# A change to a kernel

A Trainium2 kernel in Tile for eight cores. Each change is traced through the code before it is run; then its result is given, and at the end why.

## The inputs

From the reference program:

~~~python
D_MODEL = 1024
BATCH = 1
SEQ = 256
DEPTH = 2
D_MIX = D_MODEL
RG_WIDTH = D_MIX // 2
RG_BLOCKS = 8
RG_BLOCK = RG_WIDTH // RG_BLOCKS
CONV_W = 4
RG_C = 8.0
A_MIN = 0.9
A_MAX = 0.999
NSA_WIDTH = D_MIX - RG_WIDTH
HEAD_DIM = 64
N_HEADS = NSA_WIDTH // HEAD_DIM
N_KV = 2
HPG = N_HEADS // N_KV
KV_WIDTH = N_KV * HEAD_DIM
ROPE_DIM = HEAD_DIM // 4
ROPE_THETA = 500000.0
CMP_LEN = 32
CMP_STRIDE = 16
CMP_HIDDEN = 2 * HEAD_DIM
SEL_LEN = 64
SEL_TOPN = 16
WINDOW = 512
N_BRANCH = 3
Q_BLOCK = 128
EPS = 1e-6
NEG = -1e30
BIG = 1e30
N_IN = 2 * RG_WIDTH + 2 * NSA_WIDTH + 6 * KV_WIDTH + N_BRANCH * N_HEADS
kernel_name = "hybrid_rglru_nsa_parallel_heads"
_drawn_inputs = setup_float32
def setup_float32(seed: int = 0) -> dict:
    key = jax.random.key(0)
    ks = jax.random.split(key, 20)
    f32 = jnp.float32
    n = jax.random.normal
    a0 = jax.random.uniform(ks[10], (DEPTH, RG_WIDTH), f32, A_MIN, A_MAX)
    s0 = a0 ** (1.0 / RG_C)
    return {
        "x": n(ks[0], (BATCH, SEQ, D_MODEL), f32),
        "norm_g": 1.0 + 0.02 * n(ks[1], (DEPTH, D_MODEL), f32),
        "w_in": n(ks[2], (DEPTH, D_MODEL, N_IN), f32) * D_MODEL ** -0.5,
        "conv_w": n(ks[3], (DEPTH, CONV_W, RG_WIDTH), f32) * CONV_W ** -0.5,
        "conv_b": 0.01 * n(ks[4], (DEPTH, RG_WIDTH), f32),
        "rg_wr": n(ks[5], (DEPTH, RG_BLOCKS, RG_BLOCK, RG_BLOCK), f32) * RG_BLOCK ** -0.5,
        "rg_br": 0.01 * n(ks[6], (DEPTH, RG_WIDTH), f32),
        "rg_wi": n(ks[7], (DEPTH, RG_BLOCKS, RG_BLOCK, RG_BLOCK), f32) * RG_BLOCK ** -0.5,
        "rg_bi": 0.01 * n(ks[8], (DEPTH, RG_WIDTH), f32),
        "rg_lambda": jnp.log(s0) - jnp.log1p(-s0),
        "q_norm_g": 1.0 + 0.02 * n(ks[9], (DEPTH, HEAD_DIM), f32),
        "k_norm_g": 1.0 + 0.02 * n(ks[11], (DEPTH, N_BRANCH, HEAD_DIM), f32),
        "cmp_pe_k": 0.02 * n(ks[12], (DEPTH, CMP_LEN, HEAD_DIM), f32),
        "cmp_w1_k": n(ks[13], (DEPTH, CMP_LEN * HEAD_DIM, CMP_HIDDEN), f32) * (CMP_LEN * HEAD_DIM) ** -0.5,
        "cmp_w2_k": n(ks[14], (DEPTH, CMP_HIDDEN, HEAD_DIM), f32) * CMP_HIDDEN ** -0.5,
        "cmp_pe_v": 0.02 * n(ks[15], (DEPTH, CMP_LEN, HEAD_DIM), f32),
        "cmp_w1_v": n(ks[16], (DEPTH, CMP_LEN * HEAD_DIM, CMP_HIDDEN), f32) * (CMP_LEN * HEAD_DIM) ** -0.5,
        "cmp_w2_v": n(ks[17], (DEPTH, CMP_HIDDEN, HEAD_DIM), f32) * CMP_HIDDEN ** -0.5,
        "w_out": n(ks[18], (DEPTH, D_MIX, D_MODEL), f32) * D_MIX ** -0.5,
    }
def setup_float32(seed=0):
    import zlib
    import numpy as np
    out = dict(_drawn_inputs(seed))
    spreads = {}
    factors = {'norm_g': 5.013,
     'rg_br': 8.0,
     'rg_bi': 8.0,
     'q_norm_g': 8.0,
     'k_norm_g': 8.0,
     'cmp_pe_k': 8.0,
     'cmp_pe_v': 8.0,
     'conv_b': 2.727}
    for name, (base, spread) in spreads.items():
        noise = np.random.default_rng([zlib.crc32(name.encode()), seed]).standard_normal(out[name].shape)
        drawn = base * np.exp(spread * noise) if base else spread * noise
        out[name] = __import__('jax').numpy.asarray(drawn.astype(out[name].dtype))
    for name, factor in factors.items():
        out[name] = (out[name] * factor).astype(out[name].dtype)
    return out
def setup_inputs():
    return {k: jnp.asarray(v).astype(jnp.bfloat16) for k, v in setup_float32(0).items()}
~~~

## The kernel

This version passes the check below.

~~~python
import numpy as np
import ml_dtypes
import concourse.bass as bass
from concourse import mybir
BF = mybir.dt.bfloat16
F32 = mybir.dt.float32
F32R = mybir.dt.float32r
AF = mybir.ActivationFunctionType
ALU = mybir.AluOpType
AX = mybir.AxisListType
G8 = [list(range(8))]
EPS = 1e-6
CLAMP = -43.0
def input_shard_spec():
    return {}
def _tables():
    pos = np.arange(256, dtype=np.float64)
    inv = 500000.0 ** (-np.arange(8, dtype=np.float64) / 8)
    ch = np.arange(128) % 64
    def cs(p):
        c = np.ones((128, len(p)))
        s = np.zeros((128, len(p)))
        for i in range(128):
            if ch[i] < 16:
                a = p * inv[ch[i] % 8]
                c[i], s[i] = np.cos(a), np.sin(a)
        return c, s
    C, S = cs(pos)
    Cc, Sc = cs(np.arange(16) * 16.0 + 31.0)
    f = np.concatenate([C, Cc, S, Sc], axis=1)[:16].astype(np.float32)
    rot = np.zeros((128, 128))
    for m in range(128):
        if ch[m] < 8:
            rot[m + 8, m] = -1.0
        elif ch[m] < 16:
            rot[m - 8, m] = 1.0
    ident = np.eye(128)
    mask = np.where(np.arange(128)[None, :] <= np.arange(128)[:, None], 0.0, -1e30)
    t = np.arange(256)
    ce = np.arange(16) * 16 + 31
    cm = np.where(((ce[None, :] <= t[:, None]) | (t[:, None] < 31)) & (np.arange(16)[None, :] < 15), 0.0, -1e30)
    b = np.concatenate([ident, rot, mask, mask.T, cm[:128], cm[128:],
                        (t >= 31).astype(float).reshape(2, 128).T], axis=1).astype(ml_dtypes.bfloat16)
    return f, b, cm.T.astype(ml_dtypes.bfloat16)
def kernel(tc, ins, outs):
    nc = tc.nc
    out = outs[0]
    f_np, b_np, c_np = _tables()
    f_dr = nc.inline_tensor(f_np, name="tabf")
    b_dr = nc.inline_tensor(b_np, name="tabb")
    c_dr = nc.inline_tensor(c_np, name="tabc")
    sp, po, ve, sc, pe = nc.sync, nc.gpsimd, nc.vector, nc.scalar, nc.tensor
    pid = nc.partition_id()
    grp = pid // 4
    qtr = pid % 4
    from contextlib import ExitStack
    with ExitStack() as st:
        P = st.enter_context(tc.sbuf_pool(name="sb", bufs=1))
        PP = st.enter_context(tc.psum_pool(name="ps", bufs=7))
        PW = st.enter_context(tc.psum_pool(name="pw", bufs=1))
        cnt = [0]
        def sb(shape, dt, name):
            cnt[0] += 1
            return P.tile(shape, dt, name=f"{name}_{cnt[0]}")
        def ps(shape, name, dt=F32):
            cnt[0] += 1
            return PP.tile(shape, dt, name=f"{name}_{cnt[0]}", tag="ps")
        act = sc.activation
        sc.preload_act_table_set("natural_log_exp_and_others")
        def wsrc(l, lo, n):
            return ins["w_in"][l, :, bass.ds(lo, n)].rearrange("(k p) n -> p k n", p=128)
        dma = sp.dma_start
        def pair(l, name, lo, step):
            w = sb([128, 8, 128], BF, name)
            for a in range(2):
                LD.append(dma(out=w[:, :, a * 64:(a + 1) * 64], in_=wsrc(l, lo + a * step, 64)))
            return w
        LD = []
        x_nat = sb([128, 2, 1024], BF, "xnat")
        tb = sb([128, 546], BF, "tb")
        cmT_b = sb([16, 256], BF, "cmT")
        rowsg = sb([16, 128], BF, "rowsg")
        rowsa = sb([6, 128], BF, "rowsa")
        rows2 = sb([96, 128], BF, "rows2")
        lamr = sb([16, 64], BF, "lamr")
        cs_t = sb([128, 544], F32, "cs")
        pe_rows = sb([64, 128], BF, "perows")
        xown = sb([128, 2, 128], BF, "xown")
        wr_b = sb([64, 2, 2, 64], BF, "wrb")
        W = [dict(), dict()]
        for l in range(2):
            W[l]["w1"] = sb([128, 32, 64], BF, "w1bd")
            W[l]["w2"] = sb([64, 4, 128], BF, "w2")
        xsrc = ins["x"][0].rearrange("(t p) d -> p t d", p=128)
        dma(out=x_nat[:, :, 0:512], in_=xsrc[:, :, 0:512])
        dma(out=tb[:, 0:128], in_=b_dr[:, 0:128])
        dma(out=rowsg[:], in_=ins["norm_g"].rearrange("l (k p) -> (l k) p", p=128))
        dma(out=x_nat[:, :, 512:1024], in_=xsrc[:, :, 512:1024])
        po.memset(rows2[:], 0.0)
        po.memset(cs_t[:, 0:272], 1.0)
        po.memset(cs_t[:, 272:544], 0.0)
        po.dma_start(out=rows2[0:64, 0:64], in_=ins["conv_w"].rearrange("l k (b c) -> (l k b) c", c=64))
        for r0, a, n in [(64, 0, "conv_b"), (80, 0, "rg_bi"), (80, 1, "rg_br")]:
            po.dma_start(out=rows2[r0:r0 + 16, a * 64:a * 64 + 64], in_=ins[n].rearrange("l (b c) -> (l b) c", c=64))
        po.dma_start(out=lamr[:], in_=ins["rg_lambda"].rearrange("l (b c) -> (l b) c", c=64))
        wz = sb([128, 256], BF, "wz")
        ve.memset(wz[:], 0.0)
        epsb = sb([128, 1], F32, "epsb")
        ve.memset(epsb[:], EPS)
        oneb = sb([128, 1], F32, "oneb")
        ve.memset(oneb[:], 1.00000012)
        cr = sb([128, 512], F32R, "cr")
        id_r, blk_r, blkq_r, one_r = cr[:, 0:128], cr[:, 128:256], cr[:, 256:384], cr[:, 384:512]
        zx = sb([64, 260], F32R, "zx")
        vv = sb([128, 2, 2, 66], F32R, "vv")
        vc = sb([16, 66], F32R, "vc")
        hv = (slice(0, 64), slice(64, 128))
        qz = [sb([128, 256], F32R, "qz") for b in range(2)]
        chls = [sb([128, 3 - l, 256], BF, "ch") for l in range(2)]
        kc_t = sb([128, 16], F32R, "kct")
        Z0 = sb([128, 256], F32, "Z0")
        O1 = sb([128, 128], F32, "O1")
        ve.memset(Z0[:], 0.0)
        ve.memset(O1[:], 1.0)
        ve.tensor_copy(one_r, O1[:])
        ve.tensor_copy(cr[:, 128:384], Z0[:])
        ve.tensor_scalar(blk_r[0:64, 0:64], O1[0:64, 0:64], 1.0 / 64, None, op0=ALU.mult)
        ve.tensor_scalar(blk_r[64:128, 64:128], O1[64:128, 0:64], 1.0 / 64, None, op0=ALU.mult)
        ve.tensor_scalar(blkq_r[64:128], O1[64:128], 1.0 / 64, None, op0=ALU.mult)
        ve.tensor_copy(zx[:, 0:4], Z0[0:64, 0:4])
        ve.tensor_copy(kc_t[64:128], Z0[64:128, 0:16])
        for b in range(2):
            ve.tensor_copy(qz[b][hv[1 - b]], Z0[hv[1 - b]])
        ve.tensor_copy(vv[:, :, :, 64:66], O1[:, 0:8].rearrange("p (a b c) -> p a b c", a=2, b=2))
        ve.tensor_copy(vc[:, 64:66], O1[0:16, 0:2])
        ve.memset(rowsa[:], 0.0)
        ve.memset(W[0]["w1"][0:64, :, 32:64], 0.0)
        ve.memset(W[0]["w1"][64:128, :, 0:32], 0.0)
        po.memset(W[0]["w2"][:], 0.0)
        for l in range(2):
            po.memset(chls[l][:, 2 - l], 0.0)
        def load_w1(l):
            for a, n in enumerate(["cmp_w1_k", "cmp_w1_v"]):
                LD.append(dma(out=W[l]["w1"][a * 64:(a + 1) * 64, :, a * 32:(a + 1) * 32],
                              in_=ins[n][l, :, bass.ds(qtr * 32, 32)].rearrange("(j c) h -> c j h", c=64)))
        def load_w2(l):
            LD.append(dma(out=W[l]["w2"][0:32, :, 0:64], in_=ins["cmp_w2_k"][l].rearrange("(r p) c -> p r c", p=32)))
            LD.append(dma(out=W[l]["w2"][32:64, :, 64:128], in_=ins["cmp_w2_v"][l].rearrange("(r p) c -> p r c", p=32)))
        def load_gn(l):
            wg = sb([128, 8, 128], BF, "wg")
            for a, lo in enumerate((pid * 64 + 512, pid * 64 + 2304)):
                LD.append(dma(out=wg[:, :, a * 64:(a + 1) * 64], in_=wsrc(l, lo, 64)))
            W[l]["g"] = wg
            wn = sb([128, 8, 132], BF, "wn")
            for a in range(2):
                LD.append(dma(out=wn[:, :, a * 64:(a + 1) * 64], in_=wsrc(l, grp * 64 + 1920 + 256 * a, 64)))
            LD.append(dma(out=wn[:, :, 128:131], in_=wsrc(l, pid * 3 + 2816, 3)))
            W[l]["n"] = wn
        def load_o(l):
            src = ins["w_out"][l, :, bass.ds(pid * 128, 128)]
            wa = sb([64, 8, 128], BF, "wa")
            LD.append(dma(out=wa[:], in_=src[0:512].rearrange("(r p) n -> p r n", p=64)))
            wb = sb([128, 4, 128], BF, "wb")
            for a in range(4):
                LD.append(dma(out=wb[:, a], in_=src[512:1024].rearrange("(r a p) n -> a r p n", a=4, p=16)[a]))
            W[l]["o"] = (wa, wb)
        W[0]["kc"] = pair(0, "wkc", grp * 64 + 1536, 128)
        dma(out=pe_rows[:, 0:64], in_=ins["cmp_pe_k"].rearrange("l j c -> (l j) c"))
        dma(out=pe_rows[:, 64:128], in_=ins["cmp_pe_v"].rearrange("l j c -> (l j) c"))
        W[0]["xq"] = pair(0, "wxq", pid * 64, 1024)
        for a in range(2):
            dma(out=cs_t[a * 64:a * 64 + 16], in_=f_dr[:, :])
        dma(out=tb[:, 128:546], in_=b_dr[:, 128:546])
        dma(out=rowsa[0:2, 64:128], in_=ins["q_norm_g"][:, :])
        dma(out=rowsa[2:4], in_=ins["k_norm_g"][:, 1:3].rearrange("l a c -> l (a c)"))
        dma(out=rowsa[4:6, 0:64], in_=ins["k_norm_g"][:, 0])
        load_w1(0)
        W[0]["k"] = pair(0, "wk", grp * 64 + 1792, 256)
        load_gn(0)
        load_w2(0)
        dma(out=cmT_b[:], in_=c_dr[:, :])
        load_o(0)
        dma(out=xown[:], in_=ins["x"][0, :, bass.ds(pid * 128, 128)].rearrange("(t p) d -> p t d", p=128))
        for a, n in enumerate(["rg_wi", "rg_wr"]):
            po.dma_start(out=wr_b[:, :, a], in_=ins[n][:, bass.ds(pid, 1)].rearrange("l o c d -> c (l o) d"))
        def hold(lds, inst, why):
            for i in lds:
                tc.add_manual_dep(i.ins, inst.ins.name, mybir.DependencyInfo(mybir.DependencyClass.Sync, mybir.DependencyReason.DATA), reason=why)
        with tc.manual_schedule(engines={mybir.EngineType.PE, mybir.EngineType.Activation, mybir.EngineType.DVE}):
            C, Cc, S, Sc = cs_t[:, 0:256], cs_t[:, 256:272], cs_t[:, 272:528], cs_t[:, 528:544]
            ident_b, mask_b, maskT_b, cm_b = tb[:, 0:128], tb[:, 256:384], tb[:, 384:512], tb[:, 512:544]
            ve.tensor_copy(id_r, ident_b)
            def mm(o, a, b, first=False, last=False):
                return pe.matmul(o, a, b, start=first, stop=last, skip_group_check=True)
            pw = PW.tile([128, 256], F32, name="pw")
            def warm(n):
                for _ in range(n):
                    mm(pw[:], wz[:, 0:128], wz[:], True, True)
            ssq = sb([128, 2], F32, "ssq")
            ssh = sb([128, 2, 2], F32, "ssh")
            junk = sb([128, 512], BF, "junk")
            warm(13)
            rp = ps([128, 16], "rp", BF)
            pe.transpose(rp[:], rowsg[:], ident_b[0:16, 0:16])
            junk2 = sb([128, 512], F32, "junk2")
            def square(a, t, v):
                xx = x_nat[:, t, a * 512:(a + 1) * 512]
                if v:
                    ve.tensor_tensor_reduce(junk2[:], xx, xx, 1.0, 0.0, ALU.mult, ALU.add, ssh[:, a, t:t + 1])
                else:
                    act(junk[:], xx, AF.Square, accum_out=ssh[:, a, t:t + 1])
            colg = sb([128, 16], F32, "colg")
            ve.tensor_copy(colg[:], rp[:])
            square(0, 0, False)
            square(0, 1, True)
            xh = sb([128, 8, 256], BF, "xh")
            xl = sb([128, 8, 256], BF, "xl")
            for k in range(8):
                xp = ps([128, 256], "xp", BF)
                for t in range(2):
                    pe.transpose(xp[:, t * 128:(t + 1) * 128], x_nat[:, t, k * 128:(k + 1) * 128], ident_b)
                if k % 2:
                    warm(1)
                g = colg[:, k:k + 1]
                act(xh[:, k], xp[:], AF.Copy, scale=g)
                ve.scalar_tensor_tensor(xl[:, k], xp[:], g, xh[:, k], op0=ALU.mult, op1=ALU.subtract)
            square(1, 0, False)
            square(1, 1, False)
            cola = sb([128, 6], F32, "cola")
            cols = sb([128, 12], F32, "cols")
            sp8, sp16 = sb([128, 2], F32, "sp8"), sb([128, 2], F32, "sp16")
            gown = sb([128, 1], F32, "gown")
            lam, nab, lw, sp1 = lamr[:], sb([16, 64], F32, "nab"), sb([16, 128], F32R, "lw"), sb([16, 64], F32, "sp1")
            X = {}
            def lamA():
                ve.tensor_copy(lw[:, 0:64], Z0[0:16, 0:64])
                ve.tensor_scalar(sp1[:], lam, -1.0, 0.0, op0=ALU.mult, op1=ALU.max)
                ve.scalar_tensor_tensor(nab[:], lam, -1.0, lam, op0=ALU.mult, op1=ALU.min)
            def lamB():
                act(nab[:], nab[:], AF.Exp)
                act(nab[:], nab[:], AF.Ln, bias=1.0)
            def lamC():
                ve.tensor_tensor(lw[:, 64:128], sp1[:], nab[:], op=ALU.add)
            def trC():
                X["l"] = ps([128, 16], "setl")
                mm(X["l"][:], lw[:], id_r[0:16, 0:16], True, True)
            def lamD():
                for d, s in ((sp8, -8.0), (sp16, -16.0)):
                    ve.tensor_scalar(d[64:128], X["l"][64:128].rearrange("p (l b) -> p l b", b=8)[:, :, bass.ds(pid, 1)].rearrange("p l b -> p (l b)"), s, None, op0=ALU.mult)
            def trA():
                X["a"] = ps([128, 160], "seta", BF)
                pe.transpose(X["a"][:, 0:64], pe_rows[:], ident_b[0:64, 0:64])
                pe.transpose(X["a"][:, 64:160], rows2[:], ident_b[0:96, 0:96])
            def cpA():
                for l in range(2):
                    ve.tensor_copy(chls[l][:, 2 - l, 0:32], X["a"][:, 32 * l:32 * l + 32])
                ve.tensor_copy(cols[:], X["a"][:, 64:160].rearrange("p (a b) -> p a b", b=8)[:, :, bass.ds(pid, 1)].rearrange("p a b -> p (a b)"))
                ve.tensor_copy(gown[:], colg[:, bass.ds(pid + 8, 1)])
            def trB():
                X["b"] = ps([128, 6], "setb", BF)
                pe.transpose(X["b"][:], rowsa[:], ident_b[0:6, 0:6])
            def cpB():
                ve.tensor_copy(cola[:], X["b"][:])
            ir = tb[:, 0:256].rearrange("p (a n) -> p a n", a=2)
            def rope_consts(l, cola, e):
                T = {}
                gq = sb([128, 1], F32, "gq")
                T["k"] = sb([128, 2, 128], F32R, "kIR")
                T["q"] = sb([128, 2, 128], F32R, "qIR")
                e.tensor_scalar(T["k"][:], ir, cola[:, 2 + l:3 + l], None, op0=ALU.mult)
                e.tensor_scalar(gq[:], cola[:, l:l + 1], 0.125, None, op0=ALU.mult)
                e.tensor_scalar(T["q"][:].rearrange("p a (b n) -> p a b n", b=2), ir[:, :, 64:128].unsqueeze(2).broadcast_to([128, 2, 2, 64]),
                                gq[:], None, op0=ALU.mult)
                return T
            def cmp_consts(l, cola, T, e):
                T["c"] = sb([64, 2, 64], F32R, "cIR")
                e.tensor_scalar(T["c"][:], ir[0:64, :, 0:64], cola[0:64, 4 + l:5 + l], None, op0=ALU.mult)
            def rg_consts(l, cols, T, e):
                T["cd"] = sb([64, 4, 64], F32R, "cd")
                e.tensor_tensor(T["cd"][:], ident_b[0:64, 0:64].unsqueeze(1).broadcast_to([64, 4, 64]),
                                cols[0:64, 4 * l:4 * l + 4].unsqueeze(2).broadcast_to([64, 4, 64]), op=ALU.mult)
                T["wr"] = sb([64, 2, 64], F32R, "wrr")
                po.tensor_copy(T["wr"][:], wr_b[:, l])
            def gather(name, dst, src, pat="R p f -> S p R f", sizes=None):
                with tc.collective(replica_groups=G8, shared_outs=[dst], sems=1, stream=name) as cc:
                    (rs,) = cc.sems
                    inc = cc.remote_dma_broadcast_einops(dst, src, remote_sem=rs, repeat=pat, sizes=sizes)
                    cc.wait_inc(rs, inc, acquire=[dst])
            class L:
                pass
            def layer(l, xs, ssq, T):
                D = W[l]
                two = len(xs) == 2
                o = L()
                ops = {}
                def op(f):
                    ops[f.__name__] = f
                    return f
                def tile(name, shape, dt=F32):
                    t = sb(shape, dt, name)
                    setattr(o, name, t)
                    return t
                def ptile(name, shape):
                    t = ps(shape, name)
                    setattr(o, name, t)
                    return t
                def proj(pt, w, lo=0, hi=None, nx=len(xs)):
                    tot = 8 * nx
                    hi = tot if hi is None else hi
                    i0 = None
                    for n in range(lo, hi):
                        i = mm(pt, w[:, n % 8], xs[n // 8][:, n % 8], n == 0, n == tot - 1)
                        i0 = i0 or i
                    return i0
                ln_, rn, te = tile("ln", [128, 2]), tile("rn", [128, 2], F32R), tile("te", [128, 2], F32R)
                rnf = rn[:].bitcast(F32)
                @op
                def stats():
                    act(ln_[:], ssq[:], AF.Ln, scale=1.0 / 1024, bias=epsb[:])
                    act(rn[:], ln_[:], AF.Exp, scale=-0.5)
                @op
                def te_():
                    ve.tensor_scalar(te[:], ssq[:], EPS / 1024, EPS * EPS, op0=ALU.mult, op1=ALU.add)
                @op
                def pc():
                    ptile("pc", [128, 256])
                    o.first = proj(o.pc[:], D["kc"])
                @op
                def rb():
                    ptile("rb", [128, 256])
                    for t in range(2):
                        mm(o.rb[:, t * 128:(t + 1) * 128], rn[:, t:t + 1].broadcast_to([128, 128]), id_r, t == 0, True)
                @op
                def rstd():
                    act(tile("rstd", [128, 256])[:], o.rb[:], AF.Copy)
                chl = chls[l]
                ch, cl = chl[:, 0], chl[:, 1]
                @op
                def c32():
                    ve.tensor_tensor(tile("c32", [128, 256])[:], o.pc[:], o.rstd[:], op=ALU.mult)
                @op
                def chi():
                    if two:
                        act(ch, o.c32[:], AF.Copy)
                    else:
                        ve.tensor_tensor(ch, o.pc[:], o.rstd[:], op=ALU.mult)
                @op
                def clo():
                    ve.tensor_tensor(cl, o.c32[:], ch, op=ALU.subtract)
                @op
                def pk():
                    proj(ptile("pk", [128, 256])[:], D["k"])
                @op
                def px():
                    proj(ptile("px", [128, 256])[:], D["xq"])
                @op
                def pxa():
                    proj(ptile("px", [128, 256])[:], D["xq"], 0, 4 * len(xs))
                @op
                def pxb():
                    proj(o.px[:], D["xq"], 4 * len(xs))
                def head(i, n):
                    z = "pk" if i == 0 else "px"
                    sq, t1, t2, rk = (tile(m + n, [128, 256], d) for m, d in (("sq", F32R), ("t1", F32R), ("t2", F32R), ("rk", F32)))
                    def f_sq():
                        act(sq[:], getattr(o, z)[:], AF.Square)
                    def f_t1():
                        ve.tensor_tensor(t1[:], getattr(o, z)[:], C, op=ALU.mult)
                    def f_t2():
                        ve.tensor_tensor(t2[:], getattr(o, z)[:], S, op=ALU.mult)
                    def f_pm():
                        pm = ptile("pm" + n, [128, 256])
                        mm(pm[:], (blk_r, blkq_r)[i], sq[:], True)
                        for t in range(2):
                            mm(pm[:, t * 128:(t + 1) * 128], te[:, t:t + 1].broadcast_to([128, 128]), id_r, False, True)
                    def f_pr():
                        pr = ptile("pr" + n, [128, 256])
                        for a, tt in enumerate((t1, t2)):
                            mm(pr[:], T[n][:, a], tt[:], a == 0, a == 1)
                    def f_ln():
                        act(rk[:], getattr(o, "pm" + n)[:], AF.Ln)
                    def f_ex():
                        act(rk[:], rk[:], AF.Exp, scale=-0.5)
                    for m, f in (("sq", f_sq), ("t1", f_t1), ("t2", f_t2), ("pm", f_pm), ("pr", f_pr), ("ln", f_ln), ("ex", f_ex)):
                        ops[m + n] = f
                    return rk
                rkk, rkq = head(0, "k"), head(1, "q")
                kht = tile("kh", [128, 256], F32R)
                @op
                def kh():
                    ve.tensor_tensor(kht[:], o.prk[:], rkk[:], op=ALU.mult)
                @op
                def qz0():
                    ve.tensor_tensor(qz[0][hv[0]], o.prq[hv[0]], rkq[hv[0]], op=ALU.mult)
                @op
                def qz1():
                    ve.tensor_tensor(qz[1][hv[1]], o.prq[hv[1]], rkq[hv[1]], op=ALU.mult)
                @op
                def H():
                    ns = len(xs) + 1
                    ph = ptile("ph", [64, ns, 16])
                    s4 = chl[:].rearrange("p s (n j) -> p s n j", j=16)
                    for j in range(32):
                        if j < 16:
                            mm(ph[:], D["w1"][:, j], s4[:, :, 0:16, j], j == 0, False)
                        else:
                            mm(ph[:, :, 0:15], D["w1"][:, j], s4[:, :, 1:16, j - 16], False, j == 31)
                hct, hg, hpt = tile("hc", [64, 16]), tile("hg", [64, 16]), tile("hp", [64, 16], F32R)
                hall, hst = tile("hall", [64, 8, 16], F32R), tile("hs", [64, 4, 16], F32R)
                cst = tile("cst", [64, 1])
                hz = tile("hz", [64, 16])
                @op
                def hc():
                    ve.tensor_copy(cst[:], o.ph[:, len(xs), 0:1])
                    if two:
                        ve.tensor_reduce(hz[:], o.ph[:, 0:2].rearrange("p s n -> p n s"), op=ALU.add, axis=AX.X)
                        o.hz_ = hz[:]
                    else:
                        o.hz_ = o.ph[:, 0]
                    ve.tensor_scalar(hct[:], o.hz_, cst[:], CLAMP, op0=ALU.add, op1=ALU.max)
                def sig(nm, out_, in_, shape):
                    e = tile("e" + nm, shape)
                    ops[nm + "1"] = lambda: act(e[:], in_, AF.Exp, scale=-1.0)
                    ops[nm + "2"] = lambda: act(e[:], e[:], AF.Ln, bias=1.0)
                    ops[nm + "3"] = lambda: act(out_, e[:], AF.Exp, scale=-1.0)
                sig("h", hg[:], hct[:], [64, 16])
                @op
                def hpay():
                    ve.scalar_tensor_tensor(hpt[:], o.hz_, cst[:], hg[:], op0=ALU.add, op1=ALU.mult)
                    gather(f"h{l}", hall[:], hpt[:])
                w2r = tile("w2r", [64, 4, 128], F32R)
                @op
                def w2c():
                    po.tensor_copy(w2r[:], D["w2"][:])
                @op
                def hsel():
                    o.hs_i = ve.tensor_copy(hst[:], hall[:, bass.ds(grp * 4, 4)])
                @op
                def kcv():
                    pkc, pvc = ptile("pkc", [64, 16]), ptile("pvc", [16, 64])
                    for i in range(4):
                        mm(pkc[:], w2r[:, i, 0:64], hst[:, i], i == 0, i == 3)
                    for i in range(4):
                        mm(pvc[:], hst[:, i], w2r[:, i, 64:128], i == 0, i == 3)
                sqct, tcs, rkct = tile("sqc", [64, 16], F32R), [tile("tc" + str(a), [64, 16], F32R) for a in range(2)], tile("rkc", [64, 16])
                @op
                def sqc():
                    act(sqct[:], o.pkc[:], AF.Square)
                @op
                def tcx():
                    ve.tensor_tensor(tcs[0][:], o.pkc[:], Cc[0:64], op=ALU.mult)
                    ve.tensor_tensor(tcs[1][:], o.pkc[:], Sc[0:64], op=ALU.mult)
                @op
                def kcm():
                    pcm = ptile("pcm", [64, 2, 16])
                    mm(pcm[:, 0], blk_r[0:64, 0:64], sqct[:], True, True)
                    for a in range(2):
                        mm(pcm[:, 1], T["c"][:, a], tcs[a][:], False, a == 1)
                @op
                def rkc():
                    act(rkct[:], o.pcm[:, 0], AF.Ln, bias=epsb[0:64])
                    act(rkct[:], rkct[:], AF.Exp, scale=-0.5)
                @op
                def kct():
                    ve.tensor_tensor(kc_t[0:64], o.pcm[:, 1], rkct[:], op=ALU.mult)
                @op
                def vcc():
                    ve.tensor_copy(vc[:, 0:64], o.pvc[:])
                @op
                def G():
                    proj(ptile("pg", [128, 256])[:], D["g"])
                @op
                def Ga():
                    proj(ptile("pg", [128, 256])[:], D["g"], 0, 4, 1)
                @op
                def Gb():
                    proj(o.pg[:], D["g"], 4, 8, 1)
                gtt, gct, gst = tile("gt", [128, 256]), tile("gc", [128, 256]), tile("gs", [128, 256])
                @op
                def gt():
                    ve.tensor_tensor(gtt[:], o.pg[:], o.rstd[:], op=ALU.mult)
                @op
                def gc():
                    po.tensor_scalar(gct[:], gtt[:], CLAMP, None, op0=ALU.max)
                @op
                def gcv():
                    ve.tensor_scalar(gct[:], gtt[:], CLAMP, None, op0=ALU.max)
                sig("g", gst[:], gct[:], [128, 256])
                @op
                def gs():
                    po.tensor_tensor(gst[:], gst[:], gtt[:], op=ALU.mult)
                @op
                def gsv():
                    ve.tensor_tensor(gst[:], gst[:], gtt[:], op=ALU.mult)
                @op
                def zxm():
                    ve.tensor_tensor(zx[:, 4:260], o.px[0:64], o.rstd[0:64], op=ALU.mult)
                @op
                def conv():
                    pcv = ptile("pcv", [64, 256])
                    for k in range(4):
                        mm(pcv[:], T["cd"][:, k], zx[:, k + 1:k + 257], k == 0, k == 3)
                xct, rit, rst = tile("xc", [64, 256], F32R), tile("ri", [128, 256]), tile("rs", [128, 256])
                @op
                def xc():
                    act(xct[:], o.pcv[:], AF.Identity, bias=cols[0:64, 8 + l:9 + l])
                @op
                def pri():
                    mm(ptile("pri", [128, 256])[:], T["wr"][:].rearrange("p a b -> p (a b)"), xct[:], True, True)
                @op
                def ri():
                    ve.tensor_scalar(rit[:], o.pri[:], cols[:, 10 + l:11 + l], CLAMP, op0=ALU.add, op1=ALU.max)
                sig("r", rst[:], rit[:], [128, 256])
                at, a2t, gxt, ut, ht = (tile(n, [64, 256]) for n in ("a", "a2", "gx", "u", "h"))
                @op
                def a2e():
                    act(a2t[:], rst[64:128], AF.Exp, scale=sp16[64:128, l:l + 1])
                @op
                def a2l():
                    act(a2t[:], a2t[:], AF.Ln, scale=-1.0, bias=oneb[0:64])
                @op
                def a2x():
                    act(a2t[:], a2t[:], AF.Exp, scale=0.5)
                @op
                def ae():
                    act(at[:], rst[64:128], AF.Exp, scale=sp8[64:128, l:l + 1])
                @op
                def gx():
                    po.tensor_tensor(gxt[:], rst[0:64], xct[:].bitcast(F32), op=ALU.mult)
                @op
                def gxv():
                    ve.tensor_tensor(gxt[:], rst[0:64], xct[:].bitcast(F32), op=ALU.mult)
                @op
                def u():
                    ve.tensor_tensor(ut[:], a2t[:], gxt[:], op=ALU.mult)
                @op
                def scan():
                    ve.tensor_tensor_scan(ht[:], at[:], ut[:], 0.0, op0=ALU.mult, op1=ALU.add)
                Yat, Ybt = tile("Ya", [64, 256], BF), tile("Yb", [64, 256], BF)
                YA, YB = tile("YA", [64, 8, 256], BF), tile("YB", [128, 4, 256], BF)
                @op
                def Ya():
                    ve.tensor_tensor(Yat[:], ht[:], gst[0:64], op=ALU.mult)
                    gather(f"a{l}", YA[:], Yat[:])
                def proj_n(t):
                    if t == 0:
                        ptile("pn", [128, 2, 132])
                    for n in range(8):
                        mm(o.pn[:, t, 0:131], xs[0][:, n, t * 128:(t + 1) * 128], D["n"][:, n, 0:131], n == 0 and t == 0, n == 7)
                ops["N0"] = lambda: proj_n(0)
                ops["N1"] = lambda: proj_n(1)
                def vvx(t):
                    act(vv[:, t, :, 0:64], o.pn[:, t, 0:128].rearrange("p (a b) -> p a b", a=2), AF.Copy, scale=rnf[:, t:t + 1])
                def vvd(t):
                    ve.tensor_scalar(vv[:, t, :, 0:64], o.pn[:, t, 0:128].rearrange("p (a b) -> p a b", a=2), rnf[:, t:t + 1], None, op0=ALU.mult)
                for t in range(2):
                    ops[f"vv{t}"] = lambda t=t: vvx(t)
                    ops[f"vd{t}"] = lambda t=t: vvd(t)
                bgt, sgt = tile("bg", [128, 2, 3]), tile("sg", [128, 2, 3])
                @op
                def bg():
                    for t in range(2):
                        ve.tensor_scalar(bgt[:, t], o.pn[:, t, 128:131], rnf[:, t:t + 1], CLAMP, op0=ALU.mult, op1=ALU.max)
                sig("b", sgt[:], bgt[:], [128, 2, 3])
                @op
                def sgv():
                    ve.tensor_tensor(sgt[:, :, 0], sgt[:, :, 0], tb[:, 544:546], op=ALU.mult)
                nb = tile("nb", [128, 2, 2], F32R)
                def S_(t):
                    kk = 128 * (t + 1)
                    s_ps = ptile(f"S{t}", [128, 2, kk])
                    for b in range(2):
                        mm(s_ps[:, b], qz[b][:, t * 128:kk], kht[:, 0:kk], b == 0)
                    for b in range(2):
                        mm(s_ps[:, b, t * 128:kk], ident_b, mask_b, False, True)
                pts = [tile(f"PT{c}", [128, 2, 256 - 128 * c], F32R) for c in range(2)]
                def T_(c):
                    s_T = ptile(f"T{c}", [128, 2, 256 - 128 * c])
                    for b in range(2):
                        mm(s_T[:, b], kht[:, c * 128:(c + 1) * 128], qz[b][:, c * 128:256], b == 0)
                    for b in range(2):
                        mm(s_T[:, b, 0:128], ident_b, maskT_b)
                def Tn_(c):
                    s_T = getattr(o, f"T{c}")
                    for t in range(c, 2):
                        for b in range(2):
                            mm(s_T[:, b, (t - c) * 128:(t - c + 1) * 128], nb[:, t, b:b + 1].broadcast_to([128, 128]), id_r, False, True)
                for t in range(2):
                    ops[f"S{t}"] = lambda t=t: S_(t)
                    ops[f"red{t}"] = lambda t=t: ve.tensor_reduce(nb[:, t], getattr(o, f"S{t}")[:], op=ALU.max, axis=AX.X, negate=True)
                    ops[f"T{t}"] = lambda t=t: T_(t)
                    ops[f"T{t}n"] = lambda t=t: Tn_(t)
                    ops[f"PT{t}"] = lambda t=t: act(pts[t][:], getattr(o, f"T{t}")[:], AF.Exp)
                @op
                def scp():
                    p = ptile("scp", [128, 2, 16])
                    for t in range(2):
                        mm(p[:, t], qz[0][:, t * 128:(t + 1) * 128], kc_t[:], t == 0)
                    for t in range(2):
                        mm(p[:, t], ident_b, cm_b[:, 16 * t:16 * t + 16], False, True)
                nbct, ptct = tile("nbc", [128, 2], F32R), tile("ptc", [16, 256], F32R)
                @op
                def nbc():
                    ve.tensor_reduce(nbct[:], o.scp[:], op=ALU.max, axis=AX.X, negate=True)
                @op
                def stcm():
                    p = ptile("stc", [16, 256])
                    mm(p[:], kc_t[:], qz[0][:], True)
                    mm(p[:], ident_b[0:16, 0:16], cmT_b[:])
                @op
                def stcn():
                    for t in range(2):
                        mm(o.stc[:, t * 128:(t + 1) * 128], nbct[:, t:t + 1].broadcast_to([128, 16]), id_r, False, True)
                @op
                def ptc():
                    act(ptct[:], o.stc[:], AF.Exp)
                @op
                def pvs():
                    pv = ptile("pv", [128, 2, 2, 66])
                    for b in range(2):
                        mm(pv[:, 0, b], pts[0][:, b, 0:128], vv[:, 0, b], b == 0, True)
                        mm(pv[:, 1, b], pts[0][:, b, 128:256], vv[:, 0, b])
                    for b in range(2):
                        mm(pv[:, 1, b], pts[1][:, b], vv[:, 1, b], False, True)
                @op
                def pvc2():
                    p = ptile("pvcc", [128, 2, 66])
                    for t in range(2):
                        mm(p[:, t], ptct[:, t * 128:(t + 1) * 128], vc[:], t == 0, True)
                rs2, rc2 = tile("rec", [128, 2, 2]), tile("recc", [128, 2])
                ob, obc_ = tile("ob", [128, 2, 2, 64], F32R), tile("obc", [128, 2, 64], F32R)
                @op
                def recs():
                    ve.reciprocal(rs2[:], o.pv[:, :, :, 64])
                    ve.tensor_tensor(rs2[:], rs2[:], sgt[:, :, 1:3], op=ALU.mult)
                @op
                def obs():
                    ve.tensor_tensor(ob[:], o.pv[:, :, :, 0:64], rs2[:].unsqueeze(3).broadcast_to([128, 2, 2, 64]), op=ALU.mult)
                @op
                def recc():
                    ve.reciprocal(rc2[:], o.pvcc[:, :, 64])
                    ve.tensor_tensor(rc2[:], rc2[:], sgt[:, :, 0], op=ALU.mult)
                @op
                def obc():
                    ve.tensor_tensor(obc_[:], o.pvcc[:, :, 0:64], rc2[:].unsqueeze(2).broadcast_to([128, 2, 64]), op=ALU.mult)
                @op
                def pys():
                    py = ptile("py", [64, 256])
                    for b in range(2):
                        for t in range(2):
                            mm(py[:, t * 128:(t + 1) * 128], ob[:, t, b], id_r, b == 0 and t == 0)
                @op
                def pyc():
                    for t in range(2):
                        mm(o.py[:, t * 128:(t + 1) * 128], obc_[:, t], id_r, False, True)
                @op
                def Yb():
                    ve.tensor_tensor(Ybt[:], o.py[:], gst[64:128], op=ALU.mult)
                    gather(f"b{l}", YB[:], Ybt[:], "R (a p) f -> S (R p) a f", {"p": 16})
                def run(seq):
                    for s in seq.split():
                        if s in extra:
                            extra[s]()
                            continue
                        if s[0] == "w" and s[1:].isdigit():
                            warm(int(s[1:]))
                        else:
                            ops[s]()
                return o, run
            ve.tensor_tensor(ssq[:], ssh[:, 0], ssh[:, 1], op=ALU.add)
            T0, T1, extra = {}, {}, {}
            o, run = layer(0, (xh, xl), ssq, T0)
            run("te_ stats")
            extra.update(lamA=lamA, lamB=lamB, lamC=lamC, lamD=lamD, trA=trA, trB=trB, trC=trC, cpA=cpA, cpB=cpB,
                         rgT=lambda: rg_consts(0, cols, T0, ve),
                         T0c=lambda: (T0.update(rope_consts(0, cola, ve)), cmp_consts(0, cola, T0, ve)),
                         T1c=lambda: (T1.update(rope_consts(1, cola, po)), rg_consts(1, cols, T1, po), cmp_consts(1, cola, T1, po)))
            run((
                    "w5 pc trA lamA lamB cpA lamC pxa rb pk rstd c32 rgT chi pxb trB trC t2k clo cpB T0c lamD T1c w2c sqk "
                    "H sqq t1k zxm t2q conv t1q hc Ga xc pmk h1 pmq h2 lnk prq h3 pri lnq Gb hpay ri exq N0 exk qz0 r1 "
                    "qz1 N1 r2 gt prk r3 gc hsel kh a2e kcv bg ae S1 gx vcc tcx S0 b1 vv1 b2 T0 sqc red1 a2l kcm T1 vv0 "
                    "a2x red0 rkc T1n u T0n PT1 kct g1 scp PT0 stcm nbc scan b3 stcn g2 pvs sgv g3 recs ptc gs pvc2 obs "
                    "recc pys Ya obc pyc Yb"))
            po.memset(W[1]["w1"][0:64, :, 32:64], 0.0)
            po.memset(W[1]["w1"][64:128, :, 0:32], 0.0)
            po.memset(W[1]["w2"][:], 0.0)
            ld1 = len(LD)
            W[1]["kc"] = pair(1, "wkc", grp * 64 + 1536, 128)
            W[1]["k"] = pair(1, "wk", grp * 64 + 1792, 256)
            W[1]["xq"] = pair(1, "wxq", pid * 64, 1024)
            load_w1(1)
            ld2 = len(LD)
            load_gn(1)
            load_w2(1)
            load_o(1)
            hold(LD[ld1:ld2], o.hs_i, "keep the queue short for the exchange of the hidden units")
            po_ = ps([128, 256], "po")
            wo = W[0]["o"]
            for t in range(2):
                mm(po_[:, t * 128:(t + 1) * 128], xown[:, t], ident_b, t == 0)
            warm(4)
            for r in range(8):
                mm(po_[:], wo[0][:, r], o.YA[:, r])
            warm(4)
            for r in range(4):
                mm(po_[:], wo[1][:, r], o.YB[:, r], False, r == 3)
            xph = sb([128, 256], BF, "xph")
            act(xph[:], po_[:], AF.Copy, scale=gown[:])
            xha = sb([128, 8, 256], BF, "xha")
            gather("xh", xha[:], xph[:])
            xsq = sb([128, 256], F32R, "xsq")
            act(xsq[:], po_[:], AF.Square)
            pss = ps([128, 2, 2], "pss")
            for t in range(2):
                mm(pss[:, t], xsq[:, t * 128:(t + 1) * 128], one_r[:, 0:2], t == 0, True)
            sspay = sb([128, 2], F32, "sspay")
            ve.tensor_copy(sspay[:], pss[:, :, 0])
            ssa = sb([128, 8, 2], F32, "ssa")
            gather("ss", ssa[:], sspay[:])
            x2 = sb([128, 256], F32R, "x2")
            ve.tensor_copy(x2[:], po_[:])
            warm(11)
            ssq2 = sb([128, 2], F32, "ssq2")
            o, run = layer(1, (xha,), ssq2, T1)
            ve.tensor_reduce(ssq2[:], ssa[:].rearrange("p r t -> p t r"), op=ALU.add, axis=AX.X)
            run("te_ stats w2c")
            run((
                    "pk pc t2k t1k rb sqk pxa rstd pmk chi pxb H sqq lnk zxm exk conv hc pmq t1q h1 prk xc t2q Ga h2 kh "
                    "h3 pri lnq prq hpay N0 ri exq Gb r1 qz1 qz0 N1 r2 gt r3 T0 bg T1 a2e gx hsel vv0 S1 b1 a2l kcv gc "
                    "red1 S0 sqc b2 tcx b3 a2x red0 kcm ae vcc T1n u T0n rkc sgv vv1 PT1 kct scan PT0 scp stcm g1 nbc pvs "
                    "g2 stcn recs g3 ptc obs gs pvc2 pys recc Ya obc pyc Yb"))
            hold(LD[ld2:], o.first, "keep the queue short for the exchange of x")
            wo = W[1]["o"]
            pfs = [ps([128, 128], "pf") for t in range(2)]
            for t in range(2):
                mm(pfs[t][:], x2[:, t * 128:(t + 1) * 128], id_r, True)
            warm(4)
            for t in range(2):
                for r in range(8):
                    mm(pfs[t][:], o.YA[:, r, t * 128:(t + 1) * 128], wo[0][:, r])
            warm(4)
            for t in range(2):
                for r in range(4):
                    mm(pfs[t][:], o.YB[:, r, t * 128:(t + 1) * 128], wo[1][:, r], False, r == 3)
                fin = sb([128, 128], BF, "fin")
                fa = sb([128, 8, 128], BF, "fa")
                act(fin[:], pfs[t][:], AF.Copy)
                gather(f"f{t}", fa[:], fin[:])
                sp.dma_start(out=out[0, t * 128:(t + 1) * 128], in_=fa[:].rearrange("p r f -> p (r f)"))
~~~

## The check

Each version is built for the chip and then run in the instruction-level simulator with its race detector on. The run must end, and the outputs must be finite and agree with the reference within bounds. A version can fail by a data race, a semaphore race, a deadlock, NaN or inf, wrong values, a read of memory that it has not written, or a refusal by the build. The simulator fills memory that was never written with NaN and refuses most reads of bytes that still belong to an earlier tile. Tile gives a tile its slot at its first write; tiles of one tag take their slots in the order in which the code first writes them, while other ready work may be reordered; a deadlock over slots is found when the kernel is built.

## Change 1, to the kernel above

~~~diff
--- before.py
+++ after.py
@@ -12,7 +12,7 @@
 EPS = 1e-6
 CLAMP = -43.0
 def input_shard_spec():
-    return {}
+    return {"w_out": (None, None, ("core_a", "core_b", "hbm"))}
 def _tables():
     pos = np.arange(256, dtype=np.float64)
     inv = 500000.0 ** (-np.arange(8, dtype=np.float64) / 8)
@@ -70,10 +70,10 @@
         def wsrc(l, lo, n):
             return ins["w_in"][l, :, bass.ds(lo, n)].rearrange("(k p) n -> p k n", p=128)
         dma = sp.dma_start
-        def pair(l, name, lo, step):
+        def pair(l, name, lo, step, eng=sp.dma_start):
             w = sb([128, 8, 128], BF, name)
             for a in range(2):
-                LD.append(dma(out=w[:, :, a * 64:(a + 1) * 64], in_=wsrc(l, lo + a * step, 64)))
+                LD.append(eng(out=w[:, :, a * 64:(a + 1) * 64], in_=wsrc(l, lo + a * step, 64)))
             return w
         LD = []
         x_nat = sb([128, 2, 1024], BF, "xnat")
@@ -92,6 +92,7 @@
             W[l]["w1"] = sb([128, 32, 64], BF, "w1bd")
             W[l]["w2"] = sb([64, 4, 128], BF, "w2")
         xsrc = ins["x"][0].rearrange("(t p) d -> p t d", p=128)
+        W[0]["kc"] = pair(0, "wkc", grp * 64 + 1536, 128, sc.dma_start)
         dma(out=x_nat[:, :, 0:512], in_=xsrc[:, :, 0:512])
         dma(out=tb[:, 0:128], in_=b_dr[:, 0:128])
         dma(out=rowsg[:], in_=ins["norm_g"].rearrange("l (k p) -> (l k) p", p=128))
@@ -157,14 +158,9 @@
             LD.append(dma(out=wn[:, :, 128:131], in_=wsrc(l, pid * 3 + 2816, 3)))
             W[l]["n"] = wn
         def load_o(l):
-            src = ins["w_out"][l, :, bass.ds(pid * 128, 128)]
-            wa = sb([64, 8, 128], BF, "wa")
-            LD.append(dma(out=wa[:], in_=src[0:512].rearrange("(r p) n -> p r n", p=64)))
-            wb = sb([128, 4, 128], BF, "wb")
-            for a in range(4):
-                LD.append(dma(out=wb[:, a], in_=src[512:1024].rearrange("(r a p) n -> a r p n", a=4, p=16)[a]))
-            W[l]["o"] = (wa, wb)
-        W[0]["kc"] = pair(0, "wkc", grp * 64 + 1536, 128)
+            wo = sb([128, 2, 4, 128], BF, "wo")
+            LD.append(dma(out=wo[:], in_=ins["w_out"][l].rearrange("(b p a) n -> p b (a n)", b=2, a=4)))
+            W[l]["o"] = wo
         dma(out=pe_rows[:, 0:64], in_=ins["cmp_pe_k"].rearrange("l j c -> (l j) c"))
         dma(out=pe_rows[:, 64:128], in_=ins["cmp_pe_v"].rearrange("l j c -> (l j) c"))
         W[0]["xq"] = pair(0, "wxq", pid * 64, 1024)
@@ -174,8 +170,8 @@
         dma(out=rowsa[0:2, 64:128], in_=ins["q_norm_g"][:, :])
         dma(out=rowsa[2:4], in_=ins["k_norm_g"][:, 1:3].rearrange("l a c -> l (a c)"))
         dma(out=rowsa[4:6, 0:64], in_=ins["k_norm_g"][:, 0])
+        W[0]["k"] = pair(0, "wk", grp * 64 + 1792, 256)
         load_w1(0)
-        W[0]["k"] = pair(0, "wk", grp * 64 + 1792, 256)
         load_gn(0)
         load_w2(0)
         dma(out=cmT_b[:], in_=c_dr[:, :])
@@ -233,14 +229,14 @@
             lam, nab, lw, sp1 = lamr[:], sb([16, 64], F32, "nab"), sb([16, 128], F32R, "lw"), sb([16, 64], F32, "sp1")
             X = {}
             def lamA():
-                ve.tensor_copy(lw[:, 0:64], Z0[0:16, 0:64])
-                ve.tensor_scalar(sp1[:], lam, -1.0, 0.0, op0=ALU.mult, op1=ALU.max)
-                ve.scalar_tensor_tensor(nab[:], lam, -1.0, lam, op0=ALU.mult, op1=ALU.min)
+                po.tensor_copy(lw[:, 0:64], Z0[0:16, 0:64])
+                po.tensor_scalar(sp1[:], lam, -1.0, 0.0, op0=ALU.mult, op1=ALU.max)
+                po.scalar_tensor_tensor(nab[:], lam, -1.0, lam, op0=ALU.mult, op1=ALU.min)
             def lamB():
                 act(nab[:], nab[:], AF.Exp)
                 act(nab[:], nab[:], AF.Ln, bias=1.0)
             def lamC():
-                ve.tensor_tensor(lw[:, 64:128], sp1[:], nab[:], op=ALU.add)
+                po.tensor_tensor(lw[:, 64:128], sp1[:], nab[:], op=ALU.add)
             def trC():
                 X["l"] = ps([128, 16], "setl")
                 mm(X["l"][:], lw[:], id_r[0:16, 0:16], True, True)
@@ -532,16 +528,19 @@
                     ve.tensor_tensor(gxt[:], rst[0:64], xct[:].bitcast(F32), op=ALU.mult)
                 @op
                 def u():
+                    po.tensor_tensor(ut[:], a2t[:], gxt[:], op=ALU.mult)
+                @op
+                def uv():
                     ve.tensor_tensor(ut[:], a2t[:], gxt[:], op=ALU.mult)
                 @op
                 def scan():
                     ve.tensor_tensor_scan(ht[:], at[:], ut[:], 0.0, op0=ALU.mult, op1=ALU.add)
                 Yat, Ybt = tile("Ya", [64, 256], BF), tile("Yb", [64, 256], BF)
-                YA, YB = tile("YA", [64, 8, 256], BF), tile("YB", [128, 4, 256], BF)
+                YA, YB = tile("YA", [128, 4, 256], BF), tile("YB", [128, 4, 256], BF)
                 @op
                 def Ya():
                     ve.tensor_tensor(Yat[:], ht[:], gst[0:64], op=ALU.mult)
-                    gather(f"a{l}", YA[:], Yat[:])
+                    gather(f"a{l}", YA[:], Yat[:], "R (p a) f -> S (R p) a f", {"a": 4})
                 def proj_n(t):
                     if t == 0:
                         ptile("pn", [128, 2, 132])
@@ -656,7 +655,7 @@
                 @op
                 def Yb():
                     ve.tensor_tensor(Ybt[:], o.py[:], gst[64:128], op=ALU.mult)
-                    gather(f"b{l}", YB[:], Ybt[:], "R (a p) f -> S (R p) a f", {"p": 16})
+                    gather(f"b{l}", YB[:], Ybt[:], "R (p a) f -> S (R p) a f", {"a": 4})
                 def run(seq):
                     for s in seq.split():
                         if s in extra:
@@ -672,8 +671,8 @@
             o, run = layer(0, (xh, xl), ssq, T0)
             run("te_ stats")
             extra.update(lamA=lamA, lamB=lamB, lamC=lamC, lamD=lamD, trA=trA, trB=trB, trC=trC, cpA=cpA, cpB=cpB,
-                         rgT=lambda: rg_consts(0, cols, T0, ve),
-                         T0c=lambda: (T0.update(rope_consts(0, cola, ve)), cmp_consts(0, cola, T0, ve)),
+                         rgT=lambda: rg_consts(0, cols, T0, po),
+                         T0c=lambda: (T0.update(rope_consts(0, cola, po)), cmp_consts(0, cola, T0, po)),
                          T1c=lambda: (T1.update(rope_consts(1, cola, po)), rg_consts(1, cols, T1, po), cmp_consts(1, cola, T1, po)))
             run((
                     "w5 pc trA lamA lamB cpA lamC pxa rb pk rstd c32 rgT chi pxb trB trC t2k clo cpB T0c lamD T1c w2c sqk "
@@ -699,11 +698,11 @@
             for t in range(2):
                 mm(po_[:, t * 128:(t + 1) * 128], xown[:, t], ident_b, t == 0)
             warm(4)
-            for r in range(8):
-                mm(po_[:], wo[0][:, r], o.YA[:, r])
+            for r in range(4):
+                mm(po_[:], wo[:, 0, r], o.YA[:, r])
             warm(4)
             for r in range(4):
-                mm(po_[:], wo[1][:, r], o.YB[:, r], False, r == 3)
+                mm(po_[:], wo[:, 1, r], o.YB[:, r], False, r == 3)
             xph = sb([128, 256], BF, "xph")
             act(xph[:], po_[:], AF.Copy, scale=gown[:])
             xha = sb([128, 8, 256], BF, "xha")
@@ -736,12 +735,12 @@
                 mm(pfs[t][:], x2[:, t * 128:(t + 1) * 128], id_r, True)
             warm(4)
             for t in range(2):
-                for r in range(8):
-                    mm(pfs[t][:], o.YA[:, r, t * 128:(t + 1) * 128], wo[0][:, r])
+                for r in range(4):
+                    mm(pfs[t][:], o.YA[:, r, t * 128:(t + 1) * 128], wo[:, 0, r])
             warm(4)
             for t in range(2):
                 for r in range(4):
-                    mm(pfs[t][:], o.YB[:, r, t * 128:(t + 1) * 128], wo[1][:, r], False, r == 3)
+                    mm(pfs[t][:], o.YB[:, r, t * 128:(t + 1) * 128], wo[:, 1, r], False, r == 3)
                 fin = sb([128, 128], BF, "fin")
                 fa = sb([128, 8, 128], BF, "fa")
                 act(fin[:], pfs[t][:], AF.Copy)
~~~

### Trace

1. The hunks in order:
- `input_shard_spec` now splits the last dimension of `w_out` over `("core_a", "core_b", "hbm")`.
- `pair` takes an `eng`, and the layer-0 `wkc` loads move up to `sc.dma_start`.
- `load_o` makes one tile `wo` [128,2,4,128] by one DMA per layer, in place of `wa` and `wb`.
- `wk` is loaded before `load_w1(0)`.
- `lamA` and `lamC` move to `po`, writing `lw`, `sp1` and `nab`.
- `u` moves to `po`, and a name `uv` is added.
- `YA` becomes [128,4,256], and both `Ya` and `Yb` gather with `"R (p a) f -> S (R p) a f"`, a=4.
- `rgT` and `T0c` pass `po`.
- Both output projections run four YA matmuls on `wo[:, 0, r]` and four YB matmuls on `wo[:, 1, r]`.

2. The shard. Three axis names, for eight cores, suggest two values each, so 1024/8 = 128 columns and a local `w_out` of [2,1024,128]. The removed line took `bass.ds(pid * 128, 128)`, and `xown` still takes `bass.ds(pid * 128, 128)`. Does core pid receive columns pid*128 onward? The mapping from axis names to `partition_id` is not printed and the Trainium skill does not say it. This stays a residual risk; the printed lines show no contradiction.

3. `load_o` addresses. `"(b p a) n -> p b (a n)"` with b=2, a=4 leaves p = 1024/8 = 128. Partition p, half b, slot a receives row 512b + 4p + a. First: p=0,b=0,a=0 gives row 0. Middle: p=70,b=0,a=2 gives row 282. Last: p=127,b=1,a=3 gives 512+508+3 = 1023. All rows are covered once. In the local shard a and n merge, since a steps 128 elements and n has 128, so each run is 512 elements, 1024 bytes. That merge is possible because the shard is 128 wide; with a 128-column slice of a full width of 1024 it would not be.

4. Is the shape of that DMA accepted? The destination `wo[:]` is [128,2,4,128] and the source [128,2,512]. Element counts agree: 131072 on each side, and in row-major order (a n) is the order of the last two destination dimensions. Partition is dim 0 on the SBUF side, as the Trainium skill's page on DMA requires. Does the builder insist on equal ranks rather than equal counts? The bytes are right if it is accepted; this point remains open.

5. The YA gather. `Yat` is [64,256]; with a=4, p=16. Rank R, source partition 4p+a goes to destination partition 16R+p, slot a. The global channel is 64R + 4p + a = 4(16R+p) + a. R=0,p=0,a=0: partition 0, slot 0, channel 0. R=4,p=6,a=2: partition 70, slot 2, channel 256+24+2 = 282, equal to the row in step 3. R=7,p=15,a=3: partition 127, slot 3, channel 511. The weight and activation layouts agree.

6. The YB gather. The same formula gives channel 512 + 64R + 4p + a, the row of b=1. The old layout used a*16+p on both sides; the new one uses 4p+a on both sides. A mixture would give wrong values, but weight and pattern were changed together.

7. Could the strided split of the source partitions mis-address? The Trainium skill warns that an SBUF DMA pattern whose later dimension steps partitions is taken inside one row. The former pattern `"R (a p) f -> S (R p) a f"` also split the partition dimension, so the helper must already break it into parts, by a. For a fixed a the new source takes partitions a, a+4, ..., a+60, a stride in the leading dimension. The helper's own lines are not printed, so its handling of that stride is not settled here.

8. The projections. `po_` receives two `xown` matmuls, the first with start, then four with stationary `wo[:, 0, r]` [128,128] and moving `o.YA[:, r]` [128,256], then four with YB, the last with `r == 3` as stop. Contraction is 128 on both operands. r=0 covers channels 0,4,...,508; r=3 covers 3,7,...,511. Old total 8*64 + 4*128 = 1024 products per output; new total 8*128 = 1024. In the last layer `o.YA[:, r, t*128:(t+1)*128]` [128,128] against `wo[:, 0, r]` gives [tokens,128], which fits `pfs[t]`. `W[l]["o"]` is read as `wo` in both places, and no `wo[0][...]` remains.

9. `lamA` on `po`. `lam`, `Z0`, `sp1`, `nab`, `lw` are all SBUF and start at partition 0, so the Trainium skill's rule that GpSimd cannot touch PSUM is kept. Writing F32R from `po` already occurs in `w2c`. Is `scalar_tensor_tensor` legal there? The Trainium skill does not list it for GpSimd, nor forbid it. Order: `lamB` on ACT reads `nab` after `po`, `lamC` reads it after ACT, `trC` reads `lw`. These are tracked tile accesses, and Tile inserts the waits. `lamD`, which reads PSUM `X["l"]`, stays on `ve`.

10. `rgT` and `T0c` on `po`. `rope_consts` reads `ir`, `cola` and its own `gq`; `rg_consts` reads `ident_b`, `cols` and `wr_b`; `cmp_consts` reads `ir` and `cola`: all SBUF. `cpA` and `cpB`, the PSUM copies, remain on `ve`. `T1c` runs precisely these instruction forms on `po` already, broadcasts included. `T0["k"]` is filled at trace time by the lambda before `prk` looks it up; `T0["cd"]` likewise by `rgT` before `conv`.

11. `u` on `po`. `a2t` comes from ACT's `a2x`, `gxt` from `po` through `gx` in both sequences, `ut` goes to `scan` on `ve`. All are [64,256] in SBUF, partitions 0–63. Each Q7 core reads only its own partitions. The sequences name `u`, never `uv`, so `uv` is merely defined.

12. Could `po` deadlock? Its waits point to results that occur earlier in the sequence; `lamC` needs `lamB`, which needs `lamA`. Neither later `T1c` nor `w2c` is a producer for those, so no cycle forms.

13. The moved loads. `LD = []` stands before the new `pair` call, and `wsrc` and `grp` above it, so names exist. ACT may issue ordinary DMAs. The `hold` ranges start at `len(LD)` taken after layer 0, so fewer entries shift both bounds together; `load_o(1)` stays inside `LD[ld2:]`. Space falls: `wa` and `wb` took 2048+1024 bytes per partition, `wo` takes 2048; `YA` drops from 4096 to 2048.

14. Weighing: no race, cycle or unwritten read was found, and the layouts match by calculation. What is left is the rank difference in step 4, `scalar_tensor_tensor` on `po`, the strided split in step 7, and the shard order in step 2. The riskiest new access is the read of `o.YA[:, r]` against `wo[:, 0, r]`, closed by `"(b p a) n -> p b (a n)"` with `"R (p a) f -> S (R p) a f"`. The forecast is a pass, with a build refusal or wrong shard order as the likeliest alternatives.

Verdict before the run: it passes the check (chance of passing: 71 in 100).

### Result

The version was refused by the build.

~~~text
ValueError: I-376: Engine Pool is invalid for TensorScalarPtr instruction. Must be DVE. A scalar_tensor_tensor runs only on the Vector engine (DVE), and the compiler refuses the program. Use nc.vector.scalar_tensor_tensor
~~~

## Trying a fix

The I-376 message refuses a `TensorScalarPtr` instruction on engine Pool and names `scalar_tensor_tensor` as the form that must run on DVE. Steps 9 and 14 of the trace left this point open. Change 1 rewrote the third line of `lamA` as `po.scalar_tensor_tensor(nab[:], lam, -1.0, lam, op0=ALU.mult, op1=ALU.min)`, and `lamA` is called in the layer-0 sequence. That line alone set the refusal off: the only other printed call of this form, for `xl[:, k]` and in `hpay`, is already on `ve`. The repair has to issue this one instruction from `ve`. The zero fill of `lw`, the `sp1` line and `lamC` use `tensor_copy`, `tensor_scalar` and `tensor_tensor`, which the message does not name, so they stay on `po`.

~~~diff
--- before.py
+++ after.py
@@ -232,5 +232,5 @@
                 po.tensor_copy(lw[:, 0:64], Z0[0:16, 0:64])
                 po.tensor_scalar(sp1[:], lam, -1.0, 0.0, op0=ALU.mult, op1=ALU.max)
-                po.scalar_tensor_tensor(nab[:], lam, -1.0, lam, op0=ALU.mult, op1=ALU.min)
+                ve.scalar_tensor_tensor(nab[:], lam, -1.0, lam, op0=ALU.mult, op1=ALU.min)
             def lamB():
                 act(nab[:], nab[:], AF.Exp)
~~~

The instruction returns to the engine that the passing kernel used, with the same operands and place. Tile orders it before `lamB`, and `lamC` on `po` still waits for `nab`. No tile or count changes. The `wb` load of the passing kernel already had unequal ranks, so those of the call in `load_o(0)` were likely accepted. The refusal may still have hidden a wrong shard order of `w_out` or a mishandled `"R (p a) f"` gather; these risks are moderate. Chance of passing: 77 in 100.

The patched version passed the check.

The pass confirms that this one instruction had to leave `po`; the patch cures the fault for the check, though the patched version was not run on a chip. It also bears out the rest of the change in the simulator, the unequal ranks in `load_o` included. It gives up one Pool instruction of `lamA`. The text before the patch says "the only other printed call" but names two: there are two other calls, both on `ve`. No other line needs mending.

## Why change 1 failed

The rule that decides the case is that a `scalar_tensor_tensor` runs only on the Vector engine, wherever its operands lie. It comes from the build's message. Before the change `lamA` issued this call from `ve`, so the rule was kept. Shapes, operands and ordering play no part in the refusal.

On a chip. The build refuses this version, so no program exists and nothing reaches a chip.

The trace in hindsight. Step 9 went wrong. It asked "Is `scalar_tensor_tensor` legal there?", left the question unanswered, and moved on to the order of the lambda ops. Step 14 named the point again yet forecast a pass, so an open question served as permission. The printed code gave a hint: every `scalar_tensor_tensor` in the kernel that passed was on `ve`, while `po` carried only `memset`, `tensor_copy`, `tensor_scalar`, `tensor_tensor` and DMAs. `lamA` thus brought the one kind of compute call new to Pool. That hint is not proof.

Step 10's precedent from `T1c` covers `tensor_scalar`, `tensor_tensor` and the `tensor_copy` in `rg_consts`, and does not reach the `scalar_tensor_tensor` of `lamA`.

Step 12 says that `po` waits only on results earlier in the sequence, which is sound here but could not matter before the build accepted the engine. The shard, rank and gather questions of steps 2, 4 and 7 were not the refusal: the patched version leaves those lines alone and passes.

To carry over. When a change moves compute calls from `ve` to `po`, check each instruction kind separately: a `scalar_tensor_tensor` must stay on the Vector engine, even where its operands are all in SBUF and `tensor_scalar` or `tensor_tensor` beside it may run on Pool.
